# A change to a kernel

A Trainium2 kernel in Tile for eight cores. Each change is traced through the code before it is run; then its result is given, and at the end why.

## The inputs

From the reference program:

~~~python
D_MODEL = 1024
BATCH = 1
SEQ = 512
DEPTH = 1
HEAD_DIM = 64
A_Q_HEADS = 8
A_KV_HEADS = 2
A_GROUP = A_Q_HEADS // A_KV_HEADS
B_GROUPS = ((128, 1), (512, 4), (2048, 16))
B_HEADS_PER_GROUP = 4
B_HEADS = B_HEADS_PER_GROUP * len(B_GROUPS)
GRID_W = 64
ROPE_THETA = 10000.0
Q_BLOCK = 128
N_EXPERTS = 16
EXPERT_FF = 1024
EC_CAPACITY_FACTOR = 2
NORM_EPS = 1e-6
NEG_INF = -1e30
A_Q_W = A_Q_HEADS * HEAD_DIM
A_KV_W = A_KV_HEADS * HEAD_DIM
B_W = B_HEADS * HEAD_DIM
B_OUT_W = B_HEADS_PER_GROUP * HEAD_DIM
N_IN = A_Q_W + 2 * A_KV_W + 3 * B_W + 2 * D_MODEL
kernel_name = "hybrid_gqa2drope_dilated_alibi_ecmoe"
_drawn_inputs = setup_float32
def setup_float32(seed: int = 0) -> dict:
    key = jax.random.key(0)
    ks = jax.random.split(key, 16)
    f32 = jnp.float32
    nrm = lambda k, shape, fan_in: jax.random.normal(k, shape, f32) * (fan_in ** -0.5)
    gain = lambda k, shape: 1.0 + 0.02 * jax.random.normal(k, shape, f32)
    return {
        "x": jax.random.normal(ks[0], (BATCH, SEQ, D_MODEL), f32),
        "norm1_g": gain(ks[1], (DEPTH, D_MODEL)),
        "w_in": nrm(ks[2], (DEPTH, D_MODEL, N_IN), D_MODEL),
        "b_gates": 0.1 * jax.random.normal(ks[3], (DEPTH, 2 * D_MODEL), f32),
        "q_norm_g": gain(ks[4], (DEPTH, HEAD_DIM)),
        "k_norm_g": gain(ks[5], (DEPTH, HEAD_DIM)),
        "w_o_a": nrm(ks[6], (DEPTH, A_Q_W, D_MODEL), A_Q_W),
        "w_o_b": nrm(ks[7], (DEPTH, B_OUT_W, D_MODEL), B_OUT_W),
        "w_out": nrm(ks[8], (DEPTH, D_MODEL, D_MODEL), D_MODEL),
        "norm2_g": gain(ks[9], (DEPTH, D_MODEL)),
        "w_router": nrm(ks[10], (DEPTH, D_MODEL, N_EXPERTS), D_MODEL),
        "w_gate": nrm(ks[11], (DEPTH, N_EXPERTS, D_MODEL, EXPERT_FF), D_MODEL),
        "w_up": nrm(ks[12], (DEPTH, N_EXPERTS, D_MODEL, EXPERT_FF), D_MODEL),
        "w_down": nrm(ks[13], (DEPTH, N_EXPERTS, EXPERT_FF, D_MODEL), EXPERT_FF),
        "normf_g": gain(ks[14], (D_MODEL,)),
    }
def setup_float32(seed=0):
    import zlib
    import numpy as np
    out = dict(_drawn_inputs(seed))
    spreads = {}
    factors = {'norm1_g': 7.175,
     'b_gates': 7.675,
     'q_norm_g': 8.0,
     'k_norm_g': 8.0,
     'norm2_g': 3.278,
     'normf_g': 2.876}
    for name, (base, spread) in spreads.items():
        noise = np.random.default_rng([zlib.crc32(name.encode()), seed]).standard_normal(out[name].shape)
        drawn = base * np.exp(spread * noise) if base else spread * noise
        out[name] = __import__('jax').numpy.asarray(drawn.astype(out[name].dtype))
    for name, factor in factors.items():
        out[name] = (out[name] * factor).astype(out[name].dtype)
    return out
def setup_inputs():
    return {k: jnp.asarray(v).astype(jnp.bfloat16) for k, v in setup_float32(0).items()}
~~~

## The kernel

This version passes the check below.

~~~python
import numpy as np
import ml_dtypes
import concourse.bass as bass
from concourse import mybir
F32 = mybir.dt.float32
BF = mybir.dt.bfloat16
F16 = mybir.dt.float16
ALU = mybir.AluOpType
ACT = mybir.ActivationFunctionType
AX = mybir.AxisListType
G8 = [list(range(8))]
W8 = ("core_a", "core_b", "hbm")
EPS = 1e-6
NB = 832
def input_shard_spec():
    return {
        "w_o_a": (None, None, W8),
        "w_o_b": (None, None, W8),
        "w_gate": (None, W8, None, None),
        "w_up": (None, W8, None, None),
        "w_down": (None, W8, None, None),
    }
def _u_of():
    i = np.arange(4)[:, None]
    p = np.arange(128)[None, :]
    return 256 * (i >> 1) + 4 * (p >> 1) + 2 * (i & 1) + (p & 1)
def _tables():
    u = _u_of()
    bf = ml_dtypes.bfloat16
    dist = np.full((128, 2, NB), 1e30, np.float32)
    for i in range(2):
        q = u[i][:, None]
        col = 0
        for gi, tiles, n in ((1, (i, i + 2), 128), (2, (i, i + 2), 128), (0, (0, 1), 128), (0, (2, 3), 32)):
            dil = (1, 4, 16)[gi]
            for t in tiles:
                d = np.abs(q - u[t][None, :n])
                ok = (d % dil == 0) & (d <= 64 * dil)
                dist[:, i, col:col + n] = np.where(ok, d, 1e30)
                col += n
        assert col == NB
    dist = dist.astype(bf)
    slopes = np.exp2(-8.0 * np.arange(1, 13, dtype=np.float32) / 12).reshape(3, 4)
    slope = np.zeros((4, 128, 3), np.float32)
    for j in range(4):
        slope[j] = -8.0 * np.array([slopes[1, j], slopes[2, j], slopes[0, j]], np.float32)[None]
    eye = np.eye(128, dtype=np.float32)
    rev = eye[::-1].copy()
    rope = np.zeros((2, 128, 2, 4, 64), np.float32)
    for s in range(2):
        t = (u if s == 0 else 511 - u).T
        inv = (1.0 / (10000.0 ** (np.arange(0, 32, 2, dtype=np.float32) / np.float32(32)))).astype(np.float32)
        ar = (t // 64).astype(np.float32)[:, :, None] * inv
        ac = (t % 64).astype(np.float32)[:, :, None] * inv
        rope[s, :, 0] = np.concatenate([np.cos(ar), np.cos(ar), np.cos(ac), np.cos(ac)], -1)
        rope[s, :, 1] = np.concatenate([-np.sin(ar), np.sin(ar), -np.sin(ac), np.sin(ac)], -1)
    permb = np.stack([eye, rev]).astype(bf)
    perm32 = np.stack([eye, rev])
    z = np.zeros_like(eye)
    perm16 = np.stack([np.concatenate([eye, eye, z], 1), np.concatenate([rev, z, rev], 1)]).astype(np.float16)
    tw = u.reshape(-1)
    L = np.where(tw[None, :] < tw[:, None], -1e-37, 0).astype(np.float32)
    L = L.reshape(4, 128, 512).transpose(1, 0, 2).astype(bf)
    m = np.arange(128)
    pair = (m[:, None] % 64 == m[None, :] % 64).astype(np.float32)
    sel0 = (m[:, None] == m[None, :] % 64).astype(np.float32)
    sel1 = (m[:, None] == 64 + m[None, :] % 64).astype(np.float32)
    iota = np.broadcast_to(np.arange(64, dtype=np.float32)[None], (128, 64))
    c32 = np.concatenate([eye, pair, sel0, sel1], 1).astype(np.float32)
    esel = np.zeros((2, 258), np.float32)
    esel[0, 0:128] = 1
    esel[1, 128:256] = 1
    esel[0, 256] = 1
    esel[1, 257] = 1
    return dict(dist=dist, slope=slope, rope=rope, permb=permb, perm32=perm32, perm16=perm16, L=np.ascontiguousarray(L), c32=c32, esel=esel, identb=np.concatenate([eye, iota], 1).astype(bf))
def kernel(tc, ins, outs):
    nc = tc.nc
    T = {k: nc.inline_tensor(v, name="tab_" + k) for k, v in _tables().items()}
    x, w_in, out = ins["x"], ins["w_in"], outs[0]
    sync, act, dve, pool, pe = nc.sync, nc.scalar, nc.vector, nc.gpsimd, nc.tensor
    pid = sync.partition_id()
    s_, j_, kv_ = pid & 1, (pid >> 1) & 3, (pid >> 2) & 1
    cdyn = (pid >> 1) & 1
    ns_ = 1 - s_
    pperm = tc.sbuf_pool(name="perm", bufs=1)
    P0 = pperm.__enter__()
    ps_cm = tc.psum_pool(name="ps", bufs=1)
    PS = ps_cm.__enter__()
    def big(name, dt=F32):
        return PS.tile([128, 1024] if dt == F32 else [128, 2048], dt, name=name, tag="big", bufs=3)
    def sm(name, dt=F32):
        return PS.tile([128, 512] if dt == F32 else [128, 1024], dt, name=name, tag="sm", bufs=2)
    wg = P0.tile([128, 2, 8, 1024], BF, name="wg")
    wu0 = P0.tile([128, 8, 1024], BF, name="wu0")
    wo = P0.tile([128, 8, 1024], BF, name="wo")
    c32 = P0.tile([128, 512], F32, name="c32")
    identi = P0.tile([128, 192], BF, name="identi")
    identb, iota = identi[:, 0:128], identi[:, 128:192]
    gcol = P0.tile([128, 18], F32, name="gcol")
    mhalf = P0.tile([128, 16], F32, name="mhalf")
    mixr = P0.tile([128, 8, 64], F16, name="mixr")
    mixT = P0.tile([128, 512], F16, name="mixT")
    xo = P0.tile([128, 512], BF, name="xo")
    g2b = P0.tile([128, 512], BF, name="g2b")
    gfb = P0.tile([128, 512], BF, name="gfb")
    wr = P0.tile([128, 8, 16], BF, name="wr")
    Lt = P0.tile([128, 4, 512], BF, name="Lt")
    esel = P0.tile([2, 258], F32, name="esel")
    wrg = P0.tile([128, 8, 16], F32, name="wrg")
    ident32, pairm, sel0, sel1 = (c32[:, 0:128], c32[:, 128:256], c32[:, 256:384], c32[:, 384:512])
    dve.memset(mhalf[:], -0.5)
    p1cm = tc.sbuf_pool(name="ph1", bufs=1)
    P1 = p1cm.__enter__()
    xr = P1.tile([128, 4, 1024], BF, name="xr")
    permb = P1.tile([128, 128], BF, name="permb")
    perm32 = P1.tile([128, 128], F32, name="perm32")
    perm16 = P1.tile([128, 384], F16, name="perm16")
    vecs = P1.tile([18, 128], BF, name="vecs")
    sync.dma_start(out=permb[:], in_=T["permb"][bass.ds(s_, 1), :, :].rearrange("a p f -> (a p) f"))
    xv = x.rearrange("b (h n c e) d -> (b h) n c e d", h=2, n=64, c=2, e=2)
    for i in range(4):
        h = s_ if i < 2 else ns_
        c = s_ if i % 2 == 0 else ns_
        sync.dma_start(out=xr[:, i, :], in_=xv[bass.ds(h, 1), :, bass.ds(c, 1), :, :].rearrange("h n c e d -> (h c) n e d")[0])
    pool.dma_start(out=vecs[0:8, :], in_=ins["norm1_g"][0].rearrange("(k p) -> k p", p=128))
    pool.dma_start(out=vecs[8:16, :], in_=ins["norm2_g"][0].rearrange("(k p) -> k p", p=128))
    bv = ins["b_gates"][0].rearrange("(g c f) -> g c f", g=2, c=8)
    sync.dma_start(out=vecs[16:18, :], in_=bv[:, bass.ds(pid, 1), :].rearrange("g c f -> g (c f)"))
    pool.dma_start(out=identi[:], in_=T["identb"][:, :])
    wraw = P1.tile([128, 8, 768], BF, name="wraw")
    wqk = wraw[:, :, 0:384].rearrange("p k (a c) -> p k a c", c=64)
    wv_ = wraw[:, :, 512:704].rearrange("p k (a c) -> p k a c", c=64)
    wB = w_in[0, :, 768:3072].rearrange("(k p) (a j c) -> p k a j c", p=128, j=4, c=64)
    wA = w_in[0, :, 0:768].rearrange("(k p) (a c) -> p k a c", p=128, c=64)
    for k in range(0, 8, 2):
        for kk in (k, k + 1):
            sync.dma_start(out=wqk[:, kk], in_=wB[:, kk, 0:6, bass.ds(j_, 1), :].rearrange("p a j c -> p a (j c)"))
        sync.dma_start(out=wraw[:, k:k + 2, 384:448], in_=wA[:, k:k + 2, bass.ds(pid, 1), :].rearrange("p k a c -> p k (a c)"))
        sync.dma_start(out=wraw[:, k:k + 2, 448:512], in_=wA[:, k:k + 2, bass.ds(8 + kv_, 1), :].rearrange("p k a c -> p k (a c)"))
        for kk in (k, k + 1):
            sync.dma_start(out=wv_[:, kk], in_=wB[:, kk, 6:9, bass.ds(j_, 1), :].rearrange("p a j c -> p a (j c)"))
        sync.dma_start(out=wraw[:, k:k + 2, 704:768], in_=wA[:, k:k + 2, bass.ds(10 + kv_, 1), :].rearrange("p k a c -> p k (a c)"))
    sync.dma_start(out=perm32[:], in_=T["perm32"][bass.ds(s_, 1), :, :].rearrange("a p f -> (a p) f"))
    dist = P1.tile([128, 2, NB], BF, name="dist")
    sync.dma_start(out=dist[:], in_=T["dist"][:, :, :])
    slope = P1.tile([128, 3], F32, name="slope")
    sync.dma_start(out=slope[:], in_=T["slope"][bass.ds(j_, 1), :, :].rearrange("a p f -> (a p) f"))
    rope = P1.tile([128, 2, 4, 64], F32, name="rope")
    sync.dma_start(out=rope[:], in_=T["rope"][bass.ds(s_, 1), :, :, :, :].rearrange("a p c t f -> (a p) c t f"))
    qkg = P1.tile([128, 2, 64], BF, name="qkg")
    pool.dma_start(out=qkg[:, 0, :], in_=ins["q_norm_g"][0:1, :].to_broadcast([128, 64]))
    pool.dma_start(out=qkg[:, 1, :], in_=ins["k_norm_g"][0:1, :].to_broadcast([128, 64]))
    sync.dma_start(out=perm16[:], in_=T["perm16"][bass.ds(s_, 1), :, :].rearrange("a p f -> (a p) f"))
    wgr = P1.tile([128, 8, 2, 128], BF, name="wgr")
    wGv = w_in[0, :, 3072:5120].rearrange("(k p) (g c f) -> p k g c f", p=128, g=2, c=8)
    for g in range(2):
        sync.dma_start(out=wgr[:, :, g, :], in_=wGv[:, :, g, bass.ds(pid, 1), :].rearrange("p k c f -> p k (c f)"))
    woa = P1.tile([64, 8, 128], BF, name="woa")
    wob = P1.tile([128, 4, 128], BF, name="wob")
    sync.dma_start(out=woa[:], in_=ins["w_o_a"][0].rearrange("(h p) f -> p h f", p=64))
    sync.dma_start(out=wob[64:128], in_=ins["w_o_b"][0].rearrange("(h p) f -> p h f", p=64))
    sync.dma_start(out=c32[:], in_=T["c32"][:, :])
    sync.dma_start(out=wr[:], in_=ins["w_router"][0].rearrange("(k p) e -> p k e", p=128))
    for h in range(2):
        xov = x.rearrange("b (h m n c e) (s d) -> (b h) m n c e s d", h=2, m=2, n=32, c=2, e=2, s=2)
        sync.dma_start(out=xo[64 * h:64 * h + 64, :], in_=xov[bass.ds(kv_, 1), bass.ds(s_, 1), :, bass.ds(cdyn, 1), :, h, :].rearrange("h m n c e d -> (h m c) n e d")[0])
        sync.dma_start(out=g2b[64 * h:64 * h + 64, :], in_=ins["norm2_g"][0:1, 512 * h:512 * h + 512].to_broadcast([64, 512]))
        sync.dma_start(out=gfb[64 * h:64 * h + 64, :], in_=ins["normf_g"].rearrange("(a d) -> a d", a=2)[h:h + 1, :].to_broadcast([64, 512]))
    sync.dma_start(out=esel[:], in_=T["esel"][:, :])
    sync.dma_start(out=Lt[:], in_=T["L"][:, :, :])
    wov = ins["w_out"][0].rearrange("(k p) f -> p k f", p=128)
    for q in range(4):
        sync.dma_start(out=wo[:, 2 * q:2 * q + 2, :], in_=wov[:, 2 * q:2 * q + 2, :])
    for dst, nm, e in ((wg[:, 0], "w_gate", 0), (wu0[:], "w_up", 0), (wg[:, 1], "w_gate", 1)):
        v = ins[nm][0, e].rearrange("(k p) f -> p k f", p=128)
        for q in range(4):
            sync.dma_start(out=dst[:, 2 * q:2 * q + 2, :], in_=v[:, 2 * q:2 * q + 2, :])
    vps = sm("vps", BF)
    pe.transpose(vps[:, 0:18], vecs[:, :], identi[0:18, 0:18])
    dve.tensor_copy(gcol[:], vps[:, 0:18])
    hb = P1.tile([128, 2], F32, name="hb")
    dve.tensor_scalar(out=hb[:], in0=gcol[:, 16:18], scalar1=0.5, scalar2=None, op0=ALU.mult)
    xT = P1.tile([128, 4, 8, 128], BF, name="xT")
    ss = P1.tile([128, 4], F32, name="ss")
    sqs = P1.tile([128, 1024], BF, name="sqs")
    for i in range(4):
        tp = sm(f"xtp{i}", BF)
        for k in range(8):
            pe.transpose(tp[:, 128 * k:128 * k + 128], xr[:, i, 128 * k:128 * k + 128], permb[:])
        dve.tensor_copy(xT[:, i].rearrange("p k f -> p (k f)"), tp[:])
        act.activation(sqs[:], xr[:, i, :], ACT.Square, accum_out=ss[:, i:i + 1])
    sps = sm("sps")
    pe.matmul(sps[:, 0:4], perm32[:], ss[:], start=True, stop=True)
    msq = P1.tile([128, 4], F32, name="msq")
    rstd = P1.tile([128, 4], F32, name="rstd")
    dve.tensor_scalar(out=msq[:], in0=sps[:, 0:4], scalar1=1.0 / 1024, scalar2=EPS, op0=ALU.mult, op1=ALU.add)
    pool.tensor_tensor(out=rstd[:], in0=msq[:], in1=mhalf[:, 0:4], op=ALU.pow)
    whi = P1.tile([128, 8, 768], F16, name="whi")
    wlo = P1.tile([128, 8, 512], BF, name="wlo")
    for k in range(8):
        dve.tensor_scalar(out=whi[:, k, :], in0=wraw[:, k, :], scalar1=gcol[:, k:k + 1], scalar2=None, op0=ALU.mult)
        dve.scalar_tensor_tensor(out=wlo[:, k, :], in0=wraw[:, k, 0:512], scalar=gcol[:, k:k + 1], in1=whi[:, k, 0:512], op0=ALU.mult, op1=ALU.subtract)
    zt = [big("z01"), big("z23")]
    zv = big("zv")
    z1 = [zt[i // 2][:, 512 * (i % 2):512 * (i % 2) + 512] for i in range(4)]
    for k in range(8):
        for i in range(4):
            c0 = 0 if i < 2 else 192
            lhs = xT[:, i, k, :]
            pe.matmul(z1[i][:, c0:512], lhs, whi[:, k, c0:512], start=(k == 0), stop=False, skip_group_check=True)
            pe.matmul(z1[i][:, c0:512], lhs, wlo[:, k, c0:512], start=False, stop=(k == 7), skip_group_check=True)
            pe.matmul(zv[:, 256 * i:256 * i + 256], lhs, whi[:, k, 512:768], start=(k == 0 and i % 2 == 0), stop=(k == 7), skip_group_check=True)
    gq = P1.tile([128, 2, 64], F32, name="gq")
    gsw = P1.tile([128, 2, 64], F32, name="gsw")
    dve.tensor_scalar(out=gq[:, 0, :], in0=qkg[:, 0, :], scalar1=0.125, scalar2=None, op0=ALU.mult)
    dve.tensor_copy(gq[:, 1, :], qkg[:, 1, :])
    g4 = gq[:].rearrange("p a (h s f) -> p (a h) s f", h=2, s=2)
    gs4 = gsw[:].rearrange("p a (h s f) -> p (a h) s f", h=2, s=2)
    dve.tensor_copy(gs4[:, :, 0, :], g4[:, :, 1, :])
    dve.tensor_copy(gs4[:, :, 1, :], g4[:, :, 0, :])
    Cg = P1.tile([128, 4, 2, 64], F32, name="Cg")
    Sg = P1.tile([128, 4, 2, 64], F32, name="Sg")
    for a in range(2):
        pool.tensor_tensor(out=Cg[:, :, a, :], in0=rope[:, 0], in1=gq[:, a:a + 1, :].to_broadcast([128, 4, 64]), op=ALU.mult)
        pool.tensor_tensor(out=Sg[:, :, a, :], in0=rope[:, 1], in1=gsw[:, a:a + 1, :].to_broadcast([128, 4, 64]), op=ALU.mult)
    hlB = P1.tile([128, 4, 6, 2, 64], BF, name="hlB")
    zA = P1.tile([128, 4, 2, 64], F32, name="zA")
    vsb = P1.tile([128, 4, 256], F16, name="vsb")
    for i in range(4):
        r = rstd[:, i:i + 1]
        a0 = 0 if i < 2 else 3
        zb = z1[i][:, 64 * a0:384].rearrange("p (a f) -> p a f", f=64)
        act.activation(hlB[:, i, a0:6, 0, :], zb, ACT.Copy, scale=r)
        dve.scalar_tensor_tensor(out=hlB[:, i, a0:6, 1, :], in0=zb, scalar=r, in1=hlB[:, i, a0:6, 0, :], op0=ALU.mult, op1=ALU.subtract)
        dve.tensor_scalar(out=zA[:, i].rearrange("p a f -> p (a f)"), in0=z1[i][:, 384:512], scalar1=r, scalar2=None, op0=ALU.mult)
        act.activation(vsb[:, i, :], zv[:, 256 * i:256 * i + 256], ACT.Copy, scale=r)
    zsq = P1.tile([128, 8, 64], F32, name="zsq")
    zAf = zA[:].rearrange("p t a f -> p (t a) f")
    dve.tensor_tensor(out=zsq[:], in0=zAf, in1=zAf, op=ALU.mult)
    rs = P1.tile([128, 8], F32, name="rs")
    dve.tensor_reduce(out=rs[:], in_=zsq[:], axis=AX.X, op=ALU.add)
    rs2 = P1.tile([128, 8], F32, name="rs2")
    dve.tensor_scalar(out=rs2[:], in0=rs[:], scalar1=1.0 / 64, scalar2=EPS, op0=ALU.mult, op1=ALU.add)
    rs3 = P1.tile([128, 8], F32, name="rs3")
    pool.tensor_tensor(out=rs3[:], in0=rs2[:], in1=mhalf[:, 0:8], op=ALU.pow)
    zn = P1.tile([128, 8, 64], F32, name="zn")
    dve.tensor_tensor(out=zn[:], in0=zAf, in1=rs3[:].unsqueeze(2).to_broadcast([128, 8, 64]), op=ALU.mult)
    t2 = P1.tile([128, 8, 64], F32, name="t2")
    zn4 = zn[:].rearrange("p a (h s f) -> p (a h) s f", h=2, s=2)
    t24 = t2[:].rearrange("p a (h s f) -> p (a h) s f", h=2, s=2)
    sg4 = Sg[:].rearrange("p t a (h s f) -> p (t a h) s f", h=2, s=2)
    for q in range(2):
        pool.tensor_tensor(out=t24[:, :, q, :], in0=zn4[:, :, 1 - q, :], in1=sg4[:, :, q, :], op=ALU.mult)
    dve.tensor_tensor(out=zsq[:], in0=zn[:], in1=Cg[:].rearrange("p t a f -> p (t a) f"), op=ALU.mult)
    ra = P1.tile([128, 8, 64], F32, name="ra")
    dve.tensor_tensor(out=ra[:], in0=zsq[:], in1=t2[:], op=ALU.add)
    hlA = P1.tile([128, 8, 2, 64], BF, name="hlA")
    act.copy(hlA[:, :, 0, :], ra[:])
    dve.tensor_tensor(out=hlA[:, :, 1, :], in0=ra[:], in1=hlA[:, :, 0, :], op=ALU.subtract)
    KT = P1.tile([128, 4, 512], BF, name="KT")
    QB = P1.tile([128, 2, 3, 2, 128], BF, name="QB")
    QA = P1.tile([128, 4, 2, 128], BF, name="QA")
    def tdup(o_, ap):
        pe.transpose(o_[0:64], ap, identb)
        pe.transpose(o_[64:128], ap, identb)
    for i in range(4):
        tp = sm(f"kt{i}", BF)
        for g in range(3):
            pe.transpose(tp[:, 128 * g:128 * g + 128], hlB[:, i, 3 + g].rearrange("p a f -> p (a f)"), identb)
        dve.tensor_copy(KT[:, 0:3, 128 * i:128 * i + 128], tp[:, 0:384].rearrange("p (a f) -> p a f", a=3))
    for i in range(2):
        tp = sm(f"qt{i}", BF)
        for g in range(3):
            for hl in range(2):
                m = g * 2 + hl
                tdup(tp[:, 128 * m:128 * m + 128], hlB[:, i, g, hl, :])
        act.copy(QB[:, i].rearrange("p g h f -> p (g h f)"), tp[:, 0:768])
    oA = None
    ex = P1.tile([128, 512], F16, name="ex")
    def softmax_tail(S, ncol, nm, scale, name):
        p = P1.tile([128, ncol], F16, name=name + "p", tag="p", bufs=3)
        l = P1.tile([128, 1], F32, name=name + "l", tag="l", bufs=4)
        act.activation(p[:], S, ACT.Exp, bias=nm, scale=scale, accum_out=l[:])
        rl = P1.tile([128, 1], F32, name=name + "rl", tag="rl", bufs=4)
        dve.reciprocal(rl[:], l[:])
        dg = P1.tile([128, 128], F16, name=name + "dg", tag="dg", bufs=3)
        dve.tensor_scalar(out=dg[:], in0=perm16[:, 0:128], scalar1=rl[:], scalar2=None, op0=ALU.mult)
        return p, dg
    oB = sm("oB")
    for i in range(2):
        S = big(f"SB{i}")
        for gi, col in ((1, 0), (2, 256)):
            rhs = KT[:, gi, :].rearrange("p (a b f) -> p a b f", a=2, b=2)[:, :, i, :]
            for hl in range(2):
                pe.matmul(S[:, col:col + 256], QB[:, i, gi, hl, :], rhs, start=(hl == 0), stop=(hl == 1), skip_group_check=True)
        rhs2 = KT[:, 0, 256:512].rearrange("p (a f) -> p a f", a=2)[:, :, 0:32]
        for hl in range(2):
            pe.matmul(S[:, 512:768], QB[:, i, 0, hl, :], KT[:, 0, 0:256], start=(hl == 0), stop=(hl == 1), skip_group_check=True)
        for hl in range(2):
            pe.matmul(S[:, 768:832], QB[:, i, 0, hl, :], rhs2, start=(hl == 0), stop=(hl == 1), skip_group_check=True)
        sb = P1.tile([128, NB], F32, name=f"sb{i}", tag="sb", bufs=2)
        for q, (a, b) in enumerate(((0, 256), (256, 512), (512, NB))):
            dve.scalar_tensor_tensor(out=sb[:, a:b], in0=dist[:, i, a:b], scalar=slope[:, q:q + 1], in1=S[:, a:b], op0=ALU.mult, op1=ALU.add)
        mx = P1.tile([128, 1], F32, name=f"mx{i}", tag="mx", bufs=4)
        dve.tensor_reduce(out=mx[:], in_=sb[:], axis=AX.X, op=ALU.max, negate=True)
        nm = P1.tile([128, 1], F32, name=f"nm{i}", tag="nm", bufs=4)
        dve.tensor_scalar(out=nm[:], in0=mx[:], scalar1=0.125, scalar2=None, op0=ALU.mult)
        p, dg = softmax_tail(sb[:], NB, nm[:], 0.125, f"B{i}")
        PT = big(f"PTB{i}")
        chunks = [(1, i, 0, 128), (1, i + 2, 128, 128), (2, i, 256, 128), (2, i + 2, 384, 128), (0, 0, 512, 128), (0, 1, 640, 128), (0, 2, 768, 32), (0, 3, 800, 32)]
        for m, (g, t, col, n) in enumerate(chunks):
            pe.matmul(PT[0:n, 128 * m:128 * m + 128], p[:, col:col + n], dg[:], start=True, stop=True, skip_group_check=True)
        pt = P1.tile([128, 1024], F16, name=f"ptB{i}", tag="pt", bufs=2)
        act.copy(pt[:, 0:768], PT[:, 0:768])
        dve.tensor_copy(pt[0:32, 768:1024], PT[0:32, 768:1024])
        for m, (g, t, col, n) in enumerate(chunks):
            pe.matmul(oB[64:128, 128 * i:128 * i + 128], vsb[0:n, t, 64 * g:64 * g + 64], pt[0:n, 128 * m:128 * m + 128], start=(m == 0), stop=(m == 7), skip_group_check=True)
    dve.tensor_copy(ex[64:128, 0:256], oB[64:128, 0:256])
    oall = P1.tile([128, 8, 512], F16, name="oall", tag="wraw")
    with tc.collective(replica_groups=G8, shared_outs=[oall[:]], sems=2) as cc:
        cB, cA = cc.sems
        inc = cc.remote_dma_broadcast_einops(oall[64:128, :, 0:256], ex[64:128, 0:256], remote_sem=cB, repeat="R p f -> S p R f")
        for i in range(4):
            tp = sm(f"ka{i}", BF)
            pe.transpose(tp[:, 0:128], hlA[:, 2 * i + 1].rearrange("p a f -> p (a f)"), identb)
            for hl in range(2):
                tdup(tp[:, 128 + 128 * hl:256 + 128 * hl], hlA[:, 2 * i, hl, :])
            dve.tensor_copy(KT[:, 3, 128 * i:128 * i + 128], tp[:, 0:128])
            act.copy(QA[:, i].rearrange("p h f -> p (h f)"), tp[:, 128:384])
        oA = sm("oA")
        for i2 in range(2):
            S = big(f"SA{i2}")
            pp = []
            for q in range(2):
                i = 2 * i2 + q
                Sq = S[:, 512 * q:512 * q + 512]
                for hl in range(2):
                    pe.matmul(Sq, QA[:, i, hl, :], KT[:, 3, :], start=(hl == 0), stop=(hl == 1))
                nm = P1.tile([128, 1], F32, name=f"nmA{i}", tag="nm", bufs=4)
                dve.tensor_reduce(out=nm[:], in_=Sq, axis=AX.X, op=ALU.max, negate=True)
                pp.append(softmax_tail(Sq, 512, nm[:], 1.0, f"A{i}"))
            PT = big(f"PTA{i2}")
            for q in range(2):
                i = 2 * i2 + q
                p, dg = pp[q]
                for m in range(4):
                    pe.matmul(PT[:, 512 * q + 128 * m:512 * q + 128 * m + 128], p[:, 128 * m:128 * m + 128], dg[:], start=True, stop=True, skip_group_check=True)
                pt = P1.tile([128, 512], F16, name=f"ptA{i}", tag="pta", bufs=2)
                (act.copy if q else dve.tensor_copy)(pt[:], PT[:, 512 * q:512 * q + 512])
                for m in range(4):
                    pe.matmul(oA[0:64, 128 * i:128 * i + 128], vsb[:, m, 192:256], pt[:, 128 * m:128 * m + 128], start=(m == 0), stop=(m == 3), skip_group_check=True)
        act.copy(ex[0:64, :], oA[0:64, :])
        incA = cc.remote_dma_broadcast_einops(oall[0:64, :, :], ex[0:64, :], remote_sem=cA, repeat="R p f -> S p R f")
        cc.wait_inc(cB, inc, acquire=[oall[64:128, :, 0:256]])
        cc.wait_inc(cA, incA, acquire=[oall[0:64, :, :]])
    whg = P1.tile([128, 8, 256], F16, name="whg")
    for k in range(8):
        dve.tensor_scalar(out=whg[:, k, :], in0=wgr[:, k].rearrange("p g f -> p (g f)"), scalar1=gcol[:, k:k + 1], scalar2=None, op0=ALU.mult)
    zg = big("zg")
    zgs = P1.tile([128, 4, 256], F16, name="zgs")
    for i in range(4):
        for k in range(8):
            pe.matmul(zg[:, 256 * i:256 * i + 256], xT[:, i, k, :], whg[:, k, :], start=(k == 0), stop=(k == 7), skip_group_check=True)
        act.activation(zgs[:, i, :], zg[:, 256 * i:256 * i + 256], ACT.Copy, scale=rstd[:, i:i + 1])
    gT = big("gT")
    tg = P1.tile([128, 2, 512], F32, name="tg", tag="xr")
    for g in range(2):
        for w in range(4):
            o_ = gT[:, 512 * g + 128 * w:512 * g + 128 * w + 128]
            pe.matmul(o_, zgs[:, w, 128 * g:128 * g + 128], perm16[:, 128:256], start=True, stop=False, skip_group_check=True)
            pe.matmul(o_, zgs[:, 3 - w, 128 * g:128 * g + 128], perm16[:, 256:384], start=False, stop=True, skip_group_check=True)
        act.activation(tg[:, g, :], gT[:, 512 * g:512 * g + 512], ACT.Tanh, bias=hb[:, g:g + 1], scale=0.5)
    ya = sm("ya")
    yb = big("yb")
    for r in range(0, 8):
        hh = r % 2
        if r < 4:
            rr = 2 * r
            pe.matmul(yb[:, 0:256], wob[64:128, rr // 2, :], oall[64:128, rr, 0:256], start=(r == 0), stop=(r == 3), skip_group_check=True)
        else:
            rr = 2 * (r - 4) + 1
            for q in range(2):
                pe.matmul(yb[:, 512 + 128 * (1 - q):640 + 128 * (1 - q)], wob[64:128, rr // 2, :], oall[64:128, rr, 128 * q:128 * q + 128], start=(r == 4 and q == 0), stop=(r == 7), skip_group_check=True)
        if hh == 0:
            pe.matmul(ya[:], woa[:, r, :], oall[0:64, r, :], start=(r == 0), stop=False, skip_group_check=True)
        else:
            for w in range(4):
                pe.matmul(ya[:, 128 * w:128 * w + 128], woa[:, r, :], oall[0:64, r, 128 * (3 - w):128 * (3 - w) + 128], start=False, stop=(r == 7), skip_group_check=True)
    mab = P1.tile([128, 2, 512], F32, name="mab", tag="wlo")
    mb, ma = mab[:, 0, :], mab[:, 1, :]
    dve.scalar_tensor_tensor(out=mb[:, 0:256], in0=tg[:, 1, 0:256], scalar=1.0, in1=yb[:, 0:256], op0=ALU.add, op1=ALU.mult)
    dve.scalar_tensor_tensor(out=mb[:, 256:512], in0=tg[:, 1, 256:512], scalar=1.0, in1=yb[:, 512:768], op0=ALU.add, op1=ALU.mult)
    dve.scalar_tensor_tensor(out=ma, in0=tg[:, 0, :], scalar=1.0, in1=ya[:], op0=ALU.add, op1=ALU.mult)
    dve.tensor_tensor(out=mixT[:], in0=ma, in1=mb, op=ALU.add)
    with tc.collective(replica_groups=G8, shared_outs=[mixr[:]], sems=1) as cc:
        inc = cc.remote_dma_broadcast_einops(mixr[:], mixT[:], remote_sem=cc.sems[0], rearrange="R p (S f) -> S p R f")
        cc.wait_inc(cc.sems[0], inc, acquire=[mixr[:]])
    p1cm.__exit__(None, None, None)
    p2cm = tc.sbuf_pool(name="ph2", bufs=1)
    P2 = p2cm.__enter__()
    wd = P2.tile([128, 2, 8, 1024], BF, name="wd")
    wu1 = P2.tile([128, 8, 1024], BF, name="wu1")
    for k in range(8):
        dve.tensor_scalar(out=wrg[:, k, :], in0=wr[:, k, :], scalar1=gcol[:, 8 + k:9 + k], scalar2=None, op0=ALU.mult)
    xps = sm("xps")
    for k in range(8):
        for h in range(2):
            pe.matmul(xps[64 * h:64 * h + 64, :], mixr[:, k, :], wo[:, k, 512 * h:512 * h + 512], start=(k == 0), stop=(k == 7), skip_group_check=True)
    x1 = P2.tile([128, 512], F32, name="x1")
    dve.scalar_tensor_tensor(out=x1[:], in0=xps[:], scalar=0.5, in1=xo[:], op0=ALU.mult, op1=ALU.add)
    def row_rstd(pieces, name):
        n = len(pieces)
        s1 = P2.tile([128, n], F32, name=name + "s1")
        for q, xin_ in enumerate(pieces):
            scr = P2.tile([128, 512 // n], BF, name=f"{name}scr{q}")
            act.activation(scr[:], xin_, ACT.Square, accum_out=s1[:, q:q + 1])
        pp = sm(name + "ps")
        for q in range(n):
            pe.matmul(pp[:, 0:1], pairm, s1[:, q:q + 1], start=(q == 0), stop=(q == n - 1))
        s2 = P2.tile([128, 1], F32, name=name + "s2")
        dve.tensor_scalar(out=s2[:], in0=pp[:, 0:1], scalar1=1.0 / 1024, scalar2=EPS, op0=ALU.mult, op1=ALU.add)
        s3 = P2.tile([128, 1], F32, name=name + "s3")
        pool.tensor_tensor(out=s3[:], in0=s2[:], in1=mhalf[:, 0:1], op=ALU.pow)
        return s3
    r2 = row_rstd([x1[:]], "n2")
    h2 = P2.tile([128, 512], BF, name="h2")
    dve.scalar_tensor_tensor(out=h2[:], in0=x1[:], scalar=r2[:], in1=g2b[:], op0=ALU.mult, op1=ALU.mult)
    h2all = P2.tile([128, 8, 512], BF, name="h2all")
    with tc.collective(replica_groups=G8, shared_outs=[h2all[:]], sems=1) as cc:
        inc = cc.remote_dma_broadcast_einops(h2all[:], h2[:], remote_sem=cc.sems[0], repeat="R p f -> S p R f")
        cc.wait_inc(cc.sems[0], inc, acquire=[h2all[:]])
    xtp = sm("x1tp")
    for c in range(4):
        pe.transpose(xtp[:, 128 * c:128 * c + 128], x1[:, 128 * c:128 * c + 128], ident32)
    x1T = P2.tile([128, 512], F32, name="x1T")
    act.copy(x1T[:], xtp[:])
    lps = sm("lps")
    for k in range(8):
        h, c = k // 4, k % 4
        pe.matmul(lps[0:64, 0:16], x1T[:, 128 * c + 64 * h:128 * c + 64 * h + 64], wrg[:, k, :], start=(k == 0), stop=(k == 7))
    lg = P2.tile([64, 16], F32, name="lg")
    dve.tensor_scalar(out=lg[:], in0=lps[0:64, 0:16], scalar1=r2[0:64], scalar2=None, op0=ALU.mult)
    nml = P2.tile([64, 1], F32, name="nml")
    dve.tensor_reduce(out=nml[:], in_=lg[:], axis=AX.X, op=ALU.max, negate=True)
    le = P2.tile([64, 16], F32, name="le")
    lsum = P2.tile([64, 1], F32, name="lsum")
    act.activation(le[:], lg[:], ACT.Exp, bias=nml[:], accum_out=lsum[:])
    lrec = P2.tile([64, 1], F32, name="lrec")
    dve.reciprocal(lrec[:], lsum[:])
    aff = P2.tile([64, 16], F32, name="aff")
    dve.tensor_scalar(out=aff[:], in0=le[:], scalar1=lrec[:], scalar2=None, op0=ALU.mult)
    aps = sm("aps")
    pe.transpose(aps[0:16, 0:64], aff[:], c32[0:64, 0:64])
    affT = P2.tile([16, 64], F32, name="affT")
    dve.tensor_copy(affT[:], aps[0:16, 0:64])
    ain = P2.tile([2, 8, 64], F32, name="ain")
    with tc.collective(replica_groups=G8, shared_outs=[ain[:]], sems=1, stream="aff") as cc:
        inc = cc.remote_dma_broadcast_einops(ain[:], affT[:], remote_sem=cc.sems[0], rearrange="R (S e) f -> S e R f")
        cc.wait_inc(cc.sems[0], inc, acquire=[ain[:]])
    for dst, nm, e in ((wu1[:], "w_up", 1), (wd[:, 0], "w_down", 0), (wd[:, 1], "w_down", 1)):
        v = ins[nm][0, e].rearrange("(k p) f -> p k f", p=128)
        for q in range(4):
            pool.tensor_copy(dst[0:2, 2 * q:2 * q + 2, 0:1], ain[0:2, 0:2, 0:1])
            sync.dma_start(out=dst[:, 2 * q:2 * q + 2, :], in_=v[:, 2 * q:2 * q + 2, :])
    ar = ain[:].rearrange("e r f -> e (r f)")
    acp = sm("acp")
    for a in range(4):
        pe.matmul(acp[:, 2 * a:2 * a + 2], ar[:, 128 * a:128 * a + 128], esel[:, 256:258], start=True, stop=True, skip_group_check=True)
    abs_ = []
    for e in range(2):
        ab = big(f"ab{e}")
        pe.matmul(ab[:, 0:512], esel[:, 128 * e:128 * e + 128], ar, start=True, stop=True)
        abs_.append(ab)
    acol = P2.tile([128, 8], F32, name="acol")
    dve.tensor_copy(acol[:], acp[:, 0:8])
    rk = P2.tile([128, 2, 4], F32, name="rk")
    xin = P2.tile([128, 2, 8, 64], BF, name="xin")
    actT = P2.tile([128, 2, 8, 64], BF, name="actT")
    Pn = P2.tile([128, 4, 2, 64], BF, name="Pn")
    rkb = P2.tile([128, 2, 4], BF, name="rkb")
    for e in range(2):
        for a in range(4):
            sc = P2.tile([128, 512], BF, name=f"sc{e}{a}", tag="sc2", bufs=2)
            dve.scalar_tensor_tensor(out=sc[:], in0=abs_[e][:, 0:512], scalar=acol[:, 2 * a + e:2 * a + e + 1], in1=Lt[:, a, :], op0=ALU.subtract, op1=ALU.is_gt, accum_out=rk[:, e, a:a + 1])
        rps = sm(f"rps{e}")
        for b, sl in enumerate((sel0, sel1)):
            pe.matmul(rps[:, 4 * b:4 * b + 4], sl, rk[:, e, :], start=True, stop=True, skip_group_check=True)
        rkd = P2.tile([128, 8], BF, name=f"rkd{e}")
        dve.tensor_scalar(out=rkd[:].rearrange("p (a b) -> p a b", b=2), in0=rps[:, 0:8].rearrange("p (b a) -> p a b", b=2), scalar1=64.0, scalar2=None, op0=ALU.min)
        Pd = P2.tile([128, 8, 64], BF, name=f"Pd{e}")
        dve.tensor_tensor(out=Pd[:], in0=iota.unsqueeze(1).to_broadcast([128, 8, 64]), in1=rkd[:].unsqueeze(2).to_broadcast([128, 8, 64]), op=ALU.is_equal)
        xg = big(f"xg{e}")
        for c in range(4):
            for r in range(8):
                for h in range(2):
                    pe.matmul(xg[:, 512 * h + 64 * c:512 * h + 64 * c + 64], h2all[64 * h:64 * h + 64, r, 128 * c:128 * c + 128],
                              Pd[64 * h:64 * h + 64, r, :], start=(r == 0), stop=(r == 7), skip_group_check=True)
        for h in range(2):
            (act.copy if h else dve.tensor_copy)(xin[:, e, 4 * h:4 * h + 4, :].rearrange("p c f -> p (c f)"), xg[:, 512 * h:512 * h + 256])
        au = big(f"au{e}")
        for hf in range(2):
            for mat, w in ((0, wg[:, e]), (1, (wu0, wu1)[e])):
                for f in range(4 * hf, 4 * hf + 4):
                    for k in range(8):
                        pe.matmul(au[:, 512 * mat + 64 * f:512 * mat + 64 * f + 64], w[:, k, 128 * f:128 * f + 128], xin[:, e, k, :], start=(k == 0), stop=(k == 7), skip_group_check=True)
            a_ = au[:, 256 * hf:256 * hf + 256]
            u_ = au[:, 512 + 256 * hf:512 + 256 * hf + 256]
            th = P2.tile([128, 256], F32, name=f"th{e}{hf}", tag="th", bufs=2)
            act.activation(th[:], a_, ACT.Tanh, scale=0.5)
            ta = P2.tile([128, 256], F32, name=f"ta{e}{hf}", tag="ta", bufs=2)
            dve.scalar_tensor_tensor(out=ta[:], in0=th[:], scalar=1.0, in1=a_, op0=ALU.add, op1=ALU.mult)
            dve.tensor_tensor(out=actT[:, e, 4 * hf:4 * hf + 4, :].rearrange("p f s -> p (f s)"), in0=ta[:], in1=u_, op=ALU.mult)
    dve.tensor_scalar(out=rkb[:], in0=rk[:], scalar1=64.0, scalar2=None, op0=ALU.min)
    for e in range(2):
        dve.tensor_tensor(out=Pn[:, :, e, :], in0=iota.unsqueeze(1).to_broadcast([128, 4, 64]), in1=rkb[:, e, :].unsqueeze(2).to_broadcast([128, 4, 64]), op=ALU.is_equal)
    ahl = P2.tile([128, 4, 2, 2], BF, name="ahl")
    ac3 = acol[:].rearrange("p (a e) -> p a e", e=2)
    dve.tensor_copy(ahl[:, :, 0, :], ac3)
    dve.tensor_tensor(out=ahl[:, :, 1, :], in0=ac3, in1=ahl[:, :, 0, :], op=ALU.subtract)
    gps = sm("gps")
    for a in range(4):
        pe.matmul(gps[:, 0:4], Pn[:, a].rearrange("p e f -> p (e f)"), ahl[:, a].rearrange("p h e -> p (h e)"), start=(a == 0), stop=(a == 3))
    g4_ = P2.tile([128, 4], F32, name="g4")
    dve.tensor_copy(g4_[:], gps[:, 0:4])
    gs = P2.tile([128, 1], F32, name="gs")
    for e in range(2):
        q = slice(64 * e, 64 * e + 64)
        dve.tensor_tensor(out=gs[q, :], in0=g4_[q, e:e + 1], in1=g4_[q, 2 + e:3 + e], op=ALU.add)
    ghalf = P2.tile([128, 1], F32, name="ghalf")
    dve.tensor_scalar(out=ghalf[:], in0=gs[:], scalar1=0.5, scalar2=None, op0=ALU.mult)
    stp = sm("stp", BF)
    for a in range(4):
        pe.transpose(stp[:, 128 * a:128 * a + 128], Pn[:, a].rearrange("p e f -> p (e f)"), identb)
    PscT = P2.tile([128, 512], BF, name="PscT")
    dve.tensor_copy(PscT[:], stp[:, 0:512])
    x2 = P2.tile([128, 2, 256], F32, name="x2")
    y = P2.tile([128, 2, 2, 256], BF, name="y")
    crecv = [P2.tile([128, 8, 256], BF, name=f"crecv{q}") for q in range(2)]
    with tc.collective(replica_groups=G8, shared_outs=[t[:] for t in crecv], sems=2) as cc:
        incs = []
        for q in range(2):
            yps = big(f"yps{q}")
            for h in range(2):
                for f in range(8):
                    for e in range(2):
                        pe.matmul(yps[64 * e:64 * e + 64, 512 * h:512 * h + 256], actT[:, e, f, :], wd[:, e, f, 512 * h + 256 * q:512 * h + 256 * q + 256], start=(f == 0), stop=(f == 7), skip_group_check=True)
                if h:
                    dve.tensor_scalar(out=y[:, q, h, :], in0=yps[:, 512:768], scalar1=ghalf[:], scalar2=None, op0=ALU.mult)
                else:
                    act.activation(y[:, q, h, :], yps[:, 0:256], ACT.Copy, scale=ghalf[:])
            csend = P2.tile([128, 8, 256], BF, name=f"csend{q}")
            for s in range(0, 8, 4):
                cp = big(f"cp{q}{s}")
                for d in range(4):
                    for h in range(2):
                        pe.matmul(cp[64 * h:64 * h + 64, 256 * d:256 * d + 256], PscT[:, 64 * (s + d):64 * (s + d) + 64], y[:, q, h, :], start=True, stop=True, skip_group_check=True)
                (act.copy if s else dve.tensor_copy)(csend[:, s:s + 4, :].rearrange("p s f -> p (s f)"), cp[:])
            incs.append(cc.remote_dma_broadcast_einops(crecv[q][:], csend[:], remote_sem=cc.sems[q], rearrange="R p S f -> S p R f"))
        for q in range(2):
            cc.wait_inc(cc.sems[q], incs[q], acquire=[crecv[q][:]])
    for q in range(2):
        rps2 = sm(f"rsum{q}")
        for r in range(8):
            pe.matmul(rps2[:, 0:256], identb, crecv[q][:, r, :], start=(r == 0), stop=(r == 7))
        dve.tensor_tensor(out=x2[:, q, :], in0=rps2[:, 0:256], in1=x1[:, 256 * q:256 * q + 256], op=ALU.add)
    rf = row_rstd([x2[:, q, :] for q in range(2)], "nf")
    fo = P2.tile([128, 512], BF, name="fo")
    dve.scalar_tensor_tensor(out=fo[:], in0=x2[:].rearrange("p q f -> p (q f)"), scalar=rf[:], in1=gfb[:], op0=ALU.mult, op1=ALU.mult)
    fin = P2.tile([128, 8, 512], BF, name="fin")
    with tc.collective(replica_groups=G8, shared_outs=[fin[:]], sems=1) as cc:
        inc = cc.remote_dma_broadcast_einops(fin[:], fo[:], remote_sem=cc.sems[0], repeat="R p f -> S p R f")
        cc.wait_inc(cc.sems[0], inc, acquire=[fin[:]])
    ov = out.rearrange("b (h m n c e) (s f) -> (b h) m c s n e f", h=2, m=2, n=32, c=2, e=2, s=2)
    for r in range(8):
        for h in range(2):
            eng = (sync, act, sync, act, pool)[(2 * r + h) % 5]
            eng.dma_start(out=ov[r >> 2, r & 1, (r >> 1) & 1, h], in_=fin[64 * h:64 * h + 64, r, :])
    p2cm.__exit__(None, None, None)
    ps_cm.__exit__(None, None, None)
    pperm.__exit__(None, None, None)
~~~

## The check

Each version is built for the chip and then run in the instruction-level simulator with its race detector on. The run must end, and the outputs must be finite and agree with the reference within bounds. A version can fail by a data race, a semaphore race, a deadlock, NaN or inf, wrong values, a read of memory that it has not written, or a refusal by the build. The simulator fills memory that was never written with NaN and refuses most reads of bytes that still belong to an earlier tile. Tile gives a tile its slot at its first write; tiles of one tag take their slots in the order in which the code first writes them, while other ready work may be reordered; a deadlock over slots is found when the kernel is built.

## Change 1, to the kernel above

~~~diff
--- before.py
+++ after.py
@@ -566,15 +566,15 @@
     rf = row_rstd([x2[:, q, :] for q in range(2)], "nf")
     fo = P2.tile([128, 512], BF, name="fo")
     dve.scalar_tensor_tensor(out=fo[:], in0=x2[:].rearrange("p q f -> p (q f)"), scalar=rf[:], in1=gfb[:], op0=ALU.mult, op1=ALU.mult)
-    fin = P2.tile([128, 8, 512], BF, name="fin")
-    with tc.collective(replica_groups=G8, shared_outs=[fin[:]], sems=1) as cc:
-        inc = cc.remote_dma_broadcast_einops(fin[:], fo[:], remote_sem=cc.sems[0], repeat="R p f -> S p R f")
-        cc.wait_inc(cc.sems[0], inc, acquire=[fin[:]])
-    ov = out.rearrange("b (h m n c e) (s f) -> (b h) m c s n e f", h=2, m=2, n=32, c=2, e=2, s=2)
-    for r in range(8):
-        for h in range(2):
-            eng = (sync, act, sync, act, pool)[(2 * r + h) % 5]
-            eng.dma_start(out=ov[r >> 2, r & 1, (r >> 1) & 1, h], in_=fin[64 * h:64 * h + 64, r, :])
+    fin = nc.dram_tensor("fin", [512, 1024], BF)
+    with tc.collective(replica_groups=G8, shared_outs=[fin[:, :]], sems=1) as cc:
+        inc = cc.remote_dma_broadcast_einops(fin[:, :], fo[:].rearrange("(h t) f -> h t f", h=2), remote_sem=cc.sems[0], repeat="R h t f -> S (R t) (h f)")
+        cc.wait_inc(cc.sems[0], inc, acquire=[fin[:, :]])
+    ov = out.rearrange("b (g x c e) d -> c (b g) x (e d)", g=2, c=2, e=2)
+    fv = fin[:, :].rearrange("(g c m n e) d -> c g (m n) (e d)", g=2, c=2, m=2, e=2)
+    for g in range(2):
+        for c in range(2):
+            (sync, act)[c].dma_start(out=ov[c, g], in_=fv[c, g])
     p2cm.__exit__(None, None, None)
     ps_cm.__exit__(None, None, None)
     pperm.__exit__(None, None, None)
~~~

### Trace

1. Hunks, in order. There is one hunk at the end of `kernel`.
 - `fin` changes from a `P2` SBUF tile `[128, 8, 512]` to `nc.dram_tensor("fin", [512, 1024], BF)`.
 - The broadcast writes `fin[:, :]`. Its source becomes `fo[:].rearrange("(h t) f -> h t f", h=2)`, and its pattern becomes `"R h t f -> S (R t) (h f)"`. One semaphore remains, `cc.sems[0]`, with `inc` and `wait_inc(..., acquire=[fin[:, :]])`.
 - Sixteen SBUF-to-DRAM stores on three queues become four DRAM-to-DRAM copies on `sync` and `act`, through new views `ov` and `fv`.
 - No PSUM bank or pool tag changes. `ph2` loses 8*512*2 = 8192 bytes per partition.

2. Shapes of the broadcast. `fo` is `[128, 512]`, so the split gives h=2, t=64, f=512. With eight ranks R, `(R t)` is 8*64 = 512 rows and `(h f)` is 2*512 = 1024 columns, which equals `[512, 1024]`. Rank R writes rows 64R to 64R+63. Rank 0 writes rows 0..63, rank 3 writes 192..255, and rank 7 writes 448..511. The eight pieces are disjoint and cover every row. Element `fo[64h+t, f]` lands at row 64R+t, column 512h+f. Every byte therefore has one writer per receiving core, and no hole is left for the copies to read.

3. Does the column half match what `fo` holds? `x1` is built from `xps[64 * h:64 * h + 64, :]` with `wo[:, k, 512 * h:512 * h + 512]`, so partitions 64h.. hold model columns 512h... The old store used `ov[..., h]` with `(s f)`, s=h, giving the same columns. The new `(h f)` agrees.

4. Row order against the old store. Old, for rank r: h=r>>2, m=r&1, c=(r>>1)&1, and t=(n e)=2n+e, written to token 256h+128m+4n+2c+e. So r = 4h+2c+m.
 - New `fv` splits row = 256g+128c+64m+2n+e, which is 64*(4g+2c+m)+2n+e. This is the same rank with g=h.
 - `ov` splits token = 256g+4x+2c+e. With x = 32m+n this is 256g+128m+4n+2c+e, identical to the old token.

 By hand:
 - Rank 0, t=0: row 0, c=0, g=0, x=0, token 0; old token 0.
 - Rank 3, t=5: row 197 = 128+64+5, so g=0, c=1, m=1, n=2, e=1, x=34, new token 136+2+1 = 139; old token 128+8+2+1 = 139.
 - Rank 7, t=63: row 511, g=1, c=1, m=1, n=31, e=1, x=63, token 256+252+2+1 = 511; old token 511.

5. Are the merged axes legal views? In `fv`, m has stride 64 rows and n has stride 2 rows; 32*2 = 64, so `(m n)` is a single step of 2 rows with count 64. `(e d)` joins two adjacent rows of 1024 into 2048 contiguous elements. In `ov`, x steps 4 rows and `(e d)` is again 2048 contiguous. With b=1, `(b g)` is 2. `ov[c, g]` and `fv[c, g]` are both `[64, 2048]`. The four (g, c) pairs write disjoint tokens: c separates within four, g separates halves. Total 4*64*2048 = 524288 elements, the whole output. The two queues never write one byte twice.

6. Are DRAM-to-DRAM copies allowed on these queues? `sync` and `act` issue plain hardware-generated DMAs with no cast (BF to BF) and no transpose. Each copy has 64 rows of 4096 bytes, far below any descriptor limit. The copies are legal.

7. Can a copy read `fin` before a peer has written it? `cc.wait_inc(cc.sems[0], inc, acquire=[fin[:, :]])` names the whole tensor, and the copies read `fin[:, :]` after it. The acquire records the access that the reads follow. Whether the tracker handles a plain DRAM tensor as it does a pool tile is not in the printed lines; they show the access declared in full. The Trainium skill, in "DMA: Bandwidth & Descriptors", says that a full completion increment means the data has landed, and the wait uses the returned `inc`. The semaphore has one source of increments per peer, as before. The removed `fin` tile took no other wait with it.

8. Reuse hazard on `fin`: it is written once and read once in a run, and no other name shares it. A peer's early write finds no older contents in use.

9. The source pattern is the hardest place. `fo` split as `h t f` gives steps of 64 partitions, 1 partition and 1 element. The DMA page of the Trainium skill warns that an SBUF-side pattern whose non-leading dim steps whole partitions builds but mis-addresses, since the partition comes from dim 0 only. If the three dims were carried unchanged, t would run 64 rows along partitions 0 and 64, past the end of `fo`, into other tiles.
 - Here, however, the split keeps natural order: 64 steps of one partition equal one step of h. The pair is exactly 128 partitions at one step and collapses to `[128, 512]`, unlike the warned `(k p) f -> p k f`, which reorders.
 - The DMA sides need not carry one shape. `xr[:, i, :]` is `[128, 1024]`, while its source is `n e d` = `[64, 2, 1024]`, with n and e not mergeable. A destination partition axis faces two DRAM axes there, just as `fo`'s 128 partitions face (h, t) here.
 - Whether the broadcast helper collapses the pair is not printed. The suspicion stays open rather than closed, with the collapse more likely than not.

10. Remote writes into DRAM: the Trainium skill's page on hangs counts a remote DMA into HBM as a known kind of remote write. Rows of 512 elements give 1024-byte runs. No crossbar transpose is in flight, so that hang condition does not arise.

11. Operands of the declaration: `nc.dram_tensor("fin", [512, 1024], BF)` omits `kind`. The scratch tensor is neither input nor output; the default is not printed. The name `fin` collides with no `tab_` table or visible tensor.

12. Weighing. Token order, column halves, coverage and copy shapes agree. The remaining doubts are, in order, the partition split of `fo` in step 9, which would surface as stray bytes or a refusal, and the unseen handling of a plain DRAM tensor in the collective. Neither is shown to fail by the printed lines. The riskiest new access is the copies' read of `fin`, closed by `cc.wait_inc(cc.sems[0], inc, acquire=[fin[:, :]])`. The forecast is a pass, with modest confidence.

Verdict before the run: it passes the check (chance of passing: 58 in 100).

### Result

The version was refused by the build.

~~~text
AssertionError: an SBUF operand that walks partition rows in a dim other than its first is built with AP.rearrange_multi_partition, not passed as a plain AP: AP(tensor=Tile(name='fo_1563', shape=VecI64([128, 512]), dtype=dt.bfloat16, base_partition=0, manual_sbuf_range=None, manual_base_name=None, donated_from=None), offset=0, ap=[[32768, 2], [512, 64], [1, 512]], const_val=None, runtime_checks=(), dep_tracking_offset=None)
~~~

## Trying a fix

Step 9 of the trace found this source pattern and left it open, leaning to a collapse. The message's `ap=[[32768, 2], [512, 64], [1, 512]]` on `fo` is `h`, `t`, `f`: 32768 = 64*512, so `t` walks rows outside the first dim. A repair needs sources whose only partition dim is first; one send per half gives that and keeps the layout of `fin`.

~~~diff
--- before.py
+++ after.py
@@ -568,7 +568,10 @@
     dve.scalar_tensor_tensor(out=fo[:], in0=x2[:].rearrange("p q f -> p (q f)"), scalar=rf[:], in1=gfb[:], op0=ALU.mult, op1=ALU.mult)
     fin = nc.dram_tensor("fin", [512, 1024], BF)
-    with tc.collective(replica_groups=G8, shared_outs=[fin[:, :]], sems=1) as cc:
-        inc = cc.remote_dma_broadcast_einops(fin[:, :], fo[:].rearrange("(h t) f -> h t f", h=2), remote_sem=cc.sems[0], repeat="R h t f -> S (R t) (h f)")
-        cc.wait_inc(cc.sems[0], inc, acquire=[fin[:, :]])
+    with tc.collective(replica_groups=G8, shared_outs=[fin[:, :]], sems=2) as cc:
+        incs = []
+        for h in range(2):
+            incs.append(cc.remote_dma_broadcast_einops(fin[:, 512 * h:512 * h + 512], fo[64 * h:64 * h + 64, :], remote_sem=cc.sems[h], repeat="R t f -> S (R t) f"))
+        for h in range(2):
+            cc.wait_inc(cc.sems[h], incs[h], acquire=[fin[:, 512 * h:512 * h + 512]])
     ov = out.rearrange("b (g x c e) d -> c (b g) x (e d)", g=2, c=2, e=2)
     fv = fin[:, :].rearrange("(g c m n e) d -> c g (m n) (e d)", g=2, c=2, m=2, e=2)
~~~

Each source is `[64, 512]` with one partition dim, and the two sends still put `fo[64h+t, f]` at row 64R+t, column 512h+f. Each half has its own semaphore and wait, and every copy reads both halves. New risks are the grouped `(R t)` on a column slice and the second semaphore. A plain DRAM tensor in the collective may be refused next, which keeps the odds moderate. Chance of passing: 57 in 100.

The patched version passed the check.

The run confirms that two sends with one partition dim each, over `fo[64 * h:64 * h + 64, :]`, pass the whole check, values included; the patched version was not run on a chip. It cures the fault for the check and keeps the DRAM `fin` and the four copies. It gives up the single send, its one semaphore and its single wait. Whether one semaphore would serve both sends was not tried. The sentence before the patch, that a repair needs sources whose only partition dim is first, was too strict: the message itself names `AP.rearrange_multi_partition` as the way to build an operand like the first one.

## Why change 1 failed

The rule that decides comes from the message: an SBUF operand that walks partition rows in a dim other than its first may not be passed as a plain AP. It looks at which dim steps partitions, so it does not help that h and t together are one run of 128 rows.

The Trainium skill's DMA page states the matching hazard: an SBUF-side pattern whose non-leading dim steps whole partitions builds but mis-addresses, because the partition is taken from dim 0 only. Here the build stops it earlier.

Before the change, the broadcast took `fo` unsplit, with `repeat="R p f -> S p R f"`, so all partitions stayed in dim 0. The column halves were sorted out later by the stores, each of which read one slice `fin[64 * h:64 * h + 64, r, :]`.

On a chip. The build refuses this version, so no program exists and nothing reaches a chip.

The trace in hindsight. Step 9 found the exact operand and cited the page's warning. It then went wrong at "The pair is exactly 128 partitions at one step and collapses to `[128, 512]`". No printed line merges the pair; the split existed so that `repeat="R h t f -> S (R t) (h f)"` could place h in the columns, which needs h and t as separate dims.

The comparison with `xr[:, i, :]` was also unsound. That SBUF operand keeps all partitions in dim 0, and its extra axes are on the DRAM side, where the rule does not apply. The contrast with `(k p) f -> p k f` did not help either, since the rule asks which dim steps partitions and not whether the order changes.

The diff and the page's row showed a non-leading partition step, enough to forecast a failure at this operand; the builder's own assertion was not printed. So step 12 was wrong to call the copies' read of `fin` the riskiest new access and to forecast a pass while this operand was open.

Step 12 named a second doubt, a plain DRAM tensor in the collective. The patched version declares the same `fin` and passes, so that was no fault in the check. It also keeps the four copies with their views, and the row, column and token arithmetic of steps 2 to 5 holds.

To carry over. When a change splits the partition axis of an SBUF tile for a broadcast operand, write out the [step, count] pairs: if any dim after the first steps whole rows, a plain `rearrange` is refused even where the dims could merge into one run. One send per partition slice, each with its partitions in dim 0 only, avoids it. The message names `AP.rearrange_multi_partition` for an operand that has to keep such a dim.
